# A change to a kernel

A Trainium2 kernel in raw Bass. Each change is traced through the code before it is run; then its result is given, and at the end why.

## The inputs

From the reference program:

~~~python
D_MODEL = 1024
BATCH = 1
SEQ = 256
DEPTH = 1
N_HEADS = 8
N_KV_HEADS = 2
HEAD_DIM = 64
WINDOW = 128
BLOCK = 128
ATTN_Q = N_HEADS * HEAD_DIM
ATTN_KV = N_KV_HEADS * HEAD_DIM
N_BUCKETS = 32
MAX_EXACT = N_BUCKETS // 2
MAX_DISTANCE = 128
GM_WIDTH = 512
GM_GROUPS = 4
GM_GROUP_DIM = GM_WIDTH // GM_GROUPS
GM_CHUNK = 128
IN_WIDTH = ATTN_Q + 2 * ATTN_KV + 2 * GM_WIDTH + 2 * D_MODEL
N_GROUPS = 4
EXPERTS_PER_GROUP = 8
N_EXPERTS = N_GROUPS * EXPERTS_PER_GROUP
TOP_K = 2
D_EXPERT = 512
MOE_BLOCK = 128
EPS = 1e-6
NEG = -1e30
DEPTH_2 = 2
CHUNK = 64
CONV_CH = 512
CONV_WIDTH = 3
GLA_HEADS = 4
GLA_DK = 64
GLA_DV = 128
GLA_KW = GLA_HEADS * GLA_DK
GLA_VW = GLA_HEADS * GLA_DV
GATE_RANK = 16
GATE_NORMALIZER = 16.0
GATE_LOG_MIN = -1.0
MIX_WIDTH = CONV_CH + GLA_VW
IN_WIDTH_2 = 3 * CONV_CH + 2 * GLA_KW + 2 * GLA_VW + GATE_RANK
D_FF = 2816
N_EXPERTS_2 = 8
D_FF_EXPERT = 2816
N_DENSE = (DEPTH_2 + 1) // 2
N_MOE = DEPTH_2 // 2
LN_EPS = 1e-5
RMS_EPS = 1e-6
def setup_inputs(seed=0):
    out = dict(first_inputs(seed))
    for name, value in second_inputs(seed + 1).items():
        if name != "x":
            out[name + "_2"] = value
    return out
def setup_inputs(seed=0):
    import zlib
    import numpy as np
    out = dict(_drawn_inputs(seed))
    spreads = {}
    factors = {'sinks': 4.456,
     'gm_ln_g': 3.038,
     'gm_ln_b': 2.764,
     'b_router_g': 8.0,
     'b_router_e': 3.885,
     'gk_b_2': 7.548,
     'gla_norm_w_2': 5.591}
    for name, (base, spread) in spreads.items():
        noise = np.random.default_rng([zlib.crc32(name.encode()), seed]).standard_normal(out[name].shape)
        drawn = base * np.exp(spread * noise) if base else spread * noise
        out[name] = jnp.asarray(drawn.astype(out[name].dtype))
    for name, factor in factors.items():
        out[name] = (out[name] * factor).astype(out[name].dtype)
    return out
~~~

## The kernel

This version passes the check below. Parts that the changes do not touch are left out, as marked.

~~~python
from contextlib import ExitStack
import math
import numpy as np
import concourse.bass as bass
from concourse import mybir
F32 = mybir.dt.float32
I32 = mybir.dt.int32
ALU = mybir.AluOpType
ACT = mybir.ActivationFunctionType
AX = mybir.AxisListType.X
P = 128
HALF = 64
D = 1024
KD = D // P
T = 256
TT = T // P
CH = 512
# ... lines 18 to 20 left out
HEADS, HD, GROUP_HEADS = 8, 64, 4
QUAD = 4
ATTN_SCALE = HD ** -0.5
BUCKETS, MAX_EXACT, MAX_DISTANCE = 32, 16, 128
NEG = -1e30
RMS_EPS = 1e-6
LN_EPS = 1e-5
NG, EG = 4, 8
NE1 = NG * EG
F1 = 512
NE2 = 8
# ... lines 32 to 34 left out
UNITS = F2 // CH
# ... lines 36 to 41 left out
ADA_CHUNKS = 6 * D // CH
SIDE1 = (0, 1, 2, 3, 0, 1, 2)
SIDE2 = (0, 1, 2, 3, 0, 1, 2, 3, 0)
UP_BANKS = (7, 3)
GH, DK, DV, CK = 4, 64, 128, 64
GK_DIV, GK_MIN = 16.0, -1.0
ALPHA = 4.0 ** 0.25
SH1, SC1, G1, SH2, SC2, G2 = range(6)
# ... lines 50 to 59 left out
        self.sem, self.n = sem, 0
class Ring:
# ... lines 62 to 68 left out
    def loop(self, n, body):
        base, loads = self.seq, list(self.loads)
        per = 16 * (body // SLOTS)
# ... lines 72 to 77 left out
def build(nc, a, out):
    with ExitStack() as ctx:
        def sb(name, shape, dt=F32):
            return ctx.enter_context(nc.sbuf_tensor(name, shape, dt))
        def sem(name):
            return ctx.enter_context(nc.semaphore(name))
        ring = sb("ring", [P, SLOTS, SLOT])
        x = sb("x", [P, TT, D])
        hT = sb("hT", [P, KD, T])
        tok = sb("tok", [P, TT, D])
        gB = sb("gB", [P, 2, D])
        rowB = sb("rowB", [P, 2, D])
        arena = sb("arena", [P, 13824])
        ident = sb("ident", [P, P])
# ... lines 92 to 113 left out
        stat = sb("stat", [P, 128])
        newton = sb("newton", [P, 24])
        rt = sb("rt", [P, 320])
        vecC = rt[0:7 * KD, 0:P]
        rev = sb("rev", [P, NE1])
# ... lines 119 to 124 stand in the diff
        strict = sb("strict", [P, P])
        band_mask = sb("band_mask", [P, 2, P])
# ... lines 127 to 139 left out
        pT = view(0, 6, CH)
        prob = view(3072, 6, CH)
# ... lines 142 to 147 stand in the diff
        gaT = view(9728, KD, T)
        gbT = view(11776, KD, T)
# ... lines 150 to 153 left out
        reached = [gB[:, i // 2, i % 2 * CH:(i % 2 + 1) * CH] for i in range(4)] + \
                  [hT[:, 2 * i:2 * i + 2, :].rearrange("p a b -> p (a b)") for i in range(4)]
# ... lines 156 to 187 left out
        y_slot = view(6144, D)
# ... lines 189 to 191 left out
        yT = view(7936, KD, CAP2)
        ada_w = view(3072, 2, KD, CH)
        ada_part = view(11264, 2, CH)
        ps = ctx.enter_context(nc.psum_tensor("ps", [P, 8, CH], F32))
        ring_full = [sem(f"ring_full{i}") for i in range(SLOTS)]
        ring_free = sem("ring_free")
        gate_piece = [sem(f"gate_piece{i}") for i in range(PIECES)]
        up_block = sem("up_block")
        down_piece = [sem(f"down_piece{i}") for i in range(PIECES)]
        tail_full = {n: sem(f"tail_{n}") for n in ("gate", "up", "down")}
        unit_free, tail_free = sem("unit_free"), sem("tail_free")
        v_full, v_free, a_full, a_free = sem("v_full"), sem("v_free"), sem("a_full"), sem("a_free")
        PH = [{n: sem(f"{n}_{ph}") for n in ("gate_full", "up_full", "silu_done", "hid_ready", "y_free", "y_full",
# ... lines 205 to 210 stand in the diff
        got_layer, got_gains = sem("got_layer"), sem("got_gains")
        stored = sem("stored")
        consts_step, first_consts, masks_ready, consts_ready = (
            sem(s) for s in ("consts_step", "first_consts", "masks_ready", "consts_ready"))
        got_rel, got_sinks = sem("got_rel"), sem("got_sinks")
        dist_ready, reached_ready = sem("dist_ready"), sem("reached_ready")
        act_step = sem("act_step")
        quads_ready = sem("quads_ready")
# ... lines 219 to 222 left out
        S = {s: Count(sem(s)) for s in names}
        H = {s: c.sem for s, c in S.items()}
        silu_c, exps_done, sink_exp, gk_e, gk_l, router_exp = (
            sem(s) for s in ("silu_c", "exps_done", "sink_exp", "gk_e", "gk_l", "router_exp"))
# ... lines 227 to 229 left out
        def slot(s, kt, cols):
            return ring[:, s, 0:kt * cols].rearrange("p (k n) -> p k n", k=kt)
        MOE1_SEQ = ADA_CHUNKS + 8 + 4 + 9
        FFN_SEQ = MOE1_SEQ + 3 * NE1 + 3 + 8
# ... lines 234 to 236 left out
        gate_w, up_w = slot(moe2_slot(0), KD, CH), slot(moe2_slot(1), KD, CH)
        down_w = slot(moe2_slot(2), CH // P, D)
        tail_gate_w = ring[:, moe2_slot(3), 0:KD * TAIL].rearrange("p (k n) -> p k n", k=KD)
        tail_up_w = ring[:, moe2_slot(3), KD * TAIL:2 * KD * TAIL].rearrange("p (k n) -> p k n", k=KD)
# ... lines 241 to 246 stand in the diff
        A_HT = [A_FIRST - 4 - 3, A_FIRST + 24]
# ... lines 248 to 250 left out
        def _(sp):
            r = Ring()
            def load(parts):
                s, _, free = r.take(len(parts))
                if free is not None:
                    sp.wait_ge(ring_free, free)
# ... lines 257 to 337 left out
            def load_unit(e, c0, waits):
# ... lines 339 to 347 left out
                for f in range(PIECES):
                    sp.wait_ge(*waits(PIECES + 1 + f))
                    sp.dma_start(down_w[:, f:f + 1, :], down[:, f:f + 1, :]).then_inc(down_piece[f], 16)
            def load_tail(e, waits):
                c0 = UNITS * CH
                sp.wait_ge(*waits[0])
                sp.dma_start(tail_gate_w, expert_cols(wg, e, c0, TAIL)).then_inc(tail_full["gate"], 16)
                sp.wait_ge(*waits[1])
                sp.dma_start(tail_up_w, expert_cols(wu, e, c0, TAIL)).then_inc(tail_full["up"], 16)
                sp.wait_ge(*waits[2])
                sp.dma_start(tail_down_w, expert_rows(wd, e, c0, TAIL)).then_inc(tail_full["down"], 16)
# ... lines 359 to 365 left out
            with sp.Fori(1, NE2) as e:
# ... lines 367 to 375 stand in the diff
            def const(ins, wait=True):
                n[0] += 1
                ins.then_inc(consts_step, 1)
                if wait:
                    pool.wait_ge(consts_step, n[0])
            const(pool.memset(ident[:, :], 0.0))
            const(pool.affine_select(out=ident[:, :], in_=ident[:, :], compare_op=ALU.not_equal, fill=1.0, base=0,
                                     pattern=[[-1, P]], channel_multiplier=1), wait=False)
            const(pool.memset(ones[:, :], 1.0), wait=False)
# ... lines 385 to 393 left out
            const(pool.memset(starts[:, 0:1], -3e38), wait=False)
# ... lines 395 to 397 left out
            for base, fill in ((0, 1.0), (1, -1.0)):
                const(pool.affine_select(out=stepwise[:, :, :], in_=stepwise[:, :, :], compare_op=ALU.not_equal, fill=fill,
                                         base=base, pattern=[[0, QUAD], [-1, BUCKETS]], channel_multiplier=1))
# ... lines 401 to 413 left out
            const(pool.affine_select(out=chunk_triu[:, :], in_=chunk_triu[:, :], compare_op=ALU.is_ge, fill=0.0,
                                     base=0, pattern=[[1, P]], channel_multiplier=-1))
            const(pool.memset(chunk_triu[0:CK, CK:P], 0.0))
            const(pool.memset(chunk_tril[:, :], 1.0))
            const(pool.affine_select(out=chunk_tril[:, :], in_=chunk_tril[:, :], compare_op=ALU.is_ge, fill=0.0,
                                     base=-1, pattern=[[-1, P]], channel_multiplier=1))
            const(pool.memset(chunk_tril[CK:P, 0:CK], 0.0))
            const(pool.iota(iota[:, :], [[1, SL]], base=0, channel_multiplier=0, allow_small_or_imprecise_dtypes=True))
            const(pool.iota(rev[:, :], [[-1, NE1]], base=NE1, channel_multiplier=0, allow_small_or_imprecise_dtypes=True),
                  wait=False)
# ... lines 424 to 446 left out
        def _(act):
# ... lines 448 to 469 left out
            def group():
                act.wait_ge(a_full, na[0] + 1)
                na[0] += 1
                return 4 + (na[0] - 1) % 4
# ... lines 474 to 480 left out
            def sec(s, m=0):
                return modT[:, m, s * KD:(s + 1) * KD]
            def ada_copies(m, c0, c1):
                for c in range(c0, c1):
                    bank = group()
                    act.activation(ada_rows[m, c], ps[:, bank, :], ACT.Copy).then_inc(a_free, 1)
# ... lines 487 to 568 left out
            def tokens(spans):
                for t in range(TT):
                    for half in range(2):
                        bank = group()
                        dst, src = h_tok[:, t, half * CH:(half + 1) * CH], ps[:, bank, :]
                        if spans:
                            q = CH // KD
                            dst = h_tok[:, t, :].rearrange("p (k q) -> p q k", k=KD)[:, half * q:(half + 1) * q, :]
                            src = src.rearrange("p (q k) -> p q k", k=KD)
                        act.activation(dst, src, ACT.Copy).then_inc(a_free, 1)
            act.wait_ge(H["scale_ready"], 2)
            transposed(sec(SH2))
            tokens(True)
            act.wait_ge(H["router_logits"], 1)
            act.activation(rt[:, 96:104], rt[:, 80:88], ACT.Exp).then_inc(router_exp, 1)
            act.wait_ge(H["router_logits"], 2)
# ... lines 585 to 594 stand in the diff
                act.activation(gku, gku, ACT.Ln).then_inc(gk_l, 1)
                bank = group()
# ... lines 597 to 621 left out
        def _(dve):
            nv, nf = [0], [0]
            def step(ins, name="dve_step", wait=True):
                c = S[name]
                c.n += 1
                ins.then_inc(c.sem, 1)
                if wait:
                    dve.wait_ge(c.sem, c.n)
                return ins
            def group():
                nf[0] += 1
                dve.wait_ge(v_full, nf[0])
                nv[0] += 1
                return (nv[0] - 1) % 4
            def freed(ins):
                ins.then_inc(v_free, 1)
# ... lines 638 to 688 left out
            def compare(lo, hi):
                keys = CH // BUCKETS
# ... lines 691 to 697 left out
            def masked_bias(i):
# ... lines 699 to 702 left out
                for part in ((0,) if blk == 0 else (1, 0)):
                    at = blk * (2 - part) * P + c
                    ins = dve.tensor_tensor(bias[:, :, at:at + n], src, band_mask[:, part:part + 1, c:c + n]
                                            .to_broadcast([P, HEADS, n]), ALU.add)
                freed(ins)
            rows_got = 0
            def rstd(dst, src, mul, eps):
                n = src.shape[1]
                v, bits, t = (newton[:, 8 * i:8 * i + n] for i in range(3))
                step(dve.tensor_scalar(v, src, mul, eps, ALU.mult, ALU.add))
                step(dve.tensor_scalar(bits.bitcast(I32), v.bitcast(I32), 1, None, ALU.arith_shift_right))
                step(dve.tensor_scalar(dst.bitcast(I32), bits.bitcast(I32), -1.0, float(0x5f3759df),
                                       ALU.mult, ALU.add))
                for _ in range(3):
                    step(dve.tensor_tensor(t, dst, dst, ALU.mult))
                    step(dve.scalar_tensor_tensor(out=t, in0=t, scalar=-0.5, in1=v, op0=ALU.mult, op1=ALU.mult))
                    step(dve.scalar_tensor_tensor(out=dst, in0=t, scalar=1.5, in1=dst, op0=ALU.add, op1=ALU.mult))
# ... lines 720 to 736 left out
            def sec(s, m=0):
                return modT[:, m, s * KD:(s + 1) * KD]
# ... lines 739 to 746 left out
            def ada_columns(m, c0, c1):
                b = group()
                freed(dve.tensor_tensor(modT[:, m, 4 * c0:4 * c1], ps[:, b, 0:4 * (c1 - c0)],
                                        (colA, colB)[m][:, 4 * c0:4 * c1], ALU.add))
            ada_columns(0, 0, 2)
            ada_columns(0, 2, 4)
            dve.wait_ge(v_free, nv[0])
# ... lines 754 to 756 left out
            for g in range(2):
                b = group()
                freed(dve.tensor_copy(qT[:, 2 * g:2 * g + 2, :], bank2(b)))
            b = group()
            freed(dve.tensor_copy(kT, ps[:, b, 0:T]))
            b = group()
            freed(dve.tensor_copy(v_tok, ps[:, b, 0:T].rearrange("p (a b) -> p a b", a=2)))
            b = group()
# ... lines 765 to 770 stand in the diff
                for t in range(TT):
                    step(dve.tensor_tensor(v[:, t, :], v[:, t, :], g, ALU.mult))
                    if b is not None:
                        step(dve.tensor_tensor(v[:, t, :], v[:, t, :], b, ALU.add))
            def modulate(gain, shift, s_scale, s_shift, m):
                step(dve.tensor_scalar(scale_col[:, :], sec(s_scale, m), 1.0, None, ALU.add))
                if shift is None:
                    step(dve.tensor_copy(shift_col[:, :], sec(s_shift, m)))
# ... lines 779 to 783 left out
            def stats(v, t, i):
                at = 84 + 12 * t + 6 * i
                return dve.bn_stats(stat[:, at:at + 6], v[:, t, i * 512:(i + 1) * 512])
            def layer_norm(w, v, eps, done="dve_step"):
                m = w // 512
                for t in range(TT):
                    ins = dve.bn_aggr(stat[:, 108 + 2 * t:110 + 2 * t], stat[:, 84 + 12 * t:84 + 12 * t + 6 * m]
                                      .rearrange("p (a b) -> p a b", b=6))
                step(ins)
                step(dve.tensor_copy(stat[:, 80:82], stat[:, 108:112].rearrange("p (a b) -> p a b", b=2)[:, :, 1]))
                rstd(stat[:, 82:84], stat[:, 80:82], 1.0, eps)
                for t in range(TT):
                    step(dve.tensor_scalar(v[:, t, :], v[:, t, :], stat[:, 108 + 2 * t:109 + 2 * t],
                                           stat[:, 82 + t:83 + t], ALU.subtract, ALU.mult), done, wait=t == TT - 1)
# ... lines 798 to 835 left out
            for blk in range(2):
                ins = dve.tensor_tensor(stat[:, 48 + 8 * blk:56 + 8 * blk], sinkB[:, :],
# ... lines 838 to 863 left out
            for g in range(4):
                b = group()
                freed_wait(dve.tensor_tensor(gaT[:, 2 * g:2 * g + 2, :], gaT[:, 2 * g:2 * g + 2, :], bank2(b), ALU.mult))
                ins = dve.tensor_tensor(gaT[:, 2 * g:2 * g + 2, :], gaT[:, 2 * g:2 * g + 2, :],
# ... lines 868 to 877 left out
            def normed_sum(t, half, bank, gate):
                cols = slice(half * CH, (half + 1) * CH)
# ... lines 880 to 947 left out
            def ada_sums(c):
# ... lines 949 to 952 left out
                for k in range(KD):
# ... lines 954 to 956 left out
                    else:
                        ins = dve.scalar_tensor_tensor(out=part, in0=src, scalar=csT[:, 1, k:k + 1],
# ... lines 959 to 966 left out
            def dense_sum(q, downs, e, weight):
                dve.wait_ge(*downs)
                for t in range(TT):
                    for half in range(2):
                        dst = tok[:, t, half * CH:(half + 1) * CH]
                        ins = dve.scalar_tensor_tensor(out=dst, in0=ps[:, 2 * t + half, :], scalar=weight(t),
# ... lines 973 to 977 left out
            def side(q, banks, i, k):
                dve.wait_ge(q["side_full"], i * len(banks) + (len(banks) + k + 1))
                return banks[k]
            def side_free(q, banks, ins, i, k):
                ins.then_inc(q["side_free"], 1)
                dve.wait_ge(q["side_free"], i * len(banks) + (len(banks) + k + 1))
# ... lines 984 to 993 left out
            def dispatched(q, banks, i, k, width):
                for c in range(2):
# ... lines 996 to 1007 stand in the diff
                                                    .rearrange("p (a b) -> p a b", a=TT)), i, k)
# ... lines 1009 to 1013 left out
            def first_slots(q, cap):
                width = EPG1 * cap
# ... lines 1016 to 1018 left out
                dve.memset(stat[:, 127:128], 0.0).then_inc(q["y_free"], 1)
                with dve.Fori(0, NE1 // 2) as i:
                    slot_product(q, i, 2, 0, F1 // P * cap)
                    combined(q, SIDE1, i, 0)
                    picked(q, SIDE1, i, 4, width)
                    build_picks(q, i + 1, EPG1, cap)
                    slot_product(q, i, 2, 1, F1 // P * cap)
# ... lines 1026 to 1034 stand in the diff
                    dve.wait_ge(q["side_full"], j + 1)
                    dve.tensor_copy(hT[:, 2 * j:2 * j + 2, :], ps[:, j, :].rearrange("p (k n) -> p k n", k=2))\
                       .then_inc(q["side_free"], 1)
                with dve.Fori(0, NE1 // 2) as i:
                    for j in range(per):
# ... lines 1040 to 1045 stand in the diff
                    return [slot_of[:, t, bass.ds(g, 1)] for t in range(TT)]
                def build_pick(g):
# ... lines 1048 to 1060 left out
                def slotted(i):
                    for half in range(2):
                        b = side(q, SIDE2, i, half)
                        side_free(q, SIDE2, dve.tensor_copy(y_slot[0:cap, half * CH:(half + 1) * CH], ps[0:cap, b, :]),
                                  i, half)
                build_pick(0)
                build_pickw(0)
# ... lines 1068 to 1073 stand in the diff
                        for h in range(2):
                            product(i * (UNITS + 1) + u + 1, i * halves + u * 2 + (h + 1), h * 2 * cap, 2 * cap,
# ... lines 1076 to 1078 left out
                    combined(q, SIDE2, i, 2)
                    picked(q, SIDE2, i, 6, cap)
                    build_pickw(i + 1)
# ... lines 1082 to 1099 stand in the diff
                    first_slots(PH[0], CAP1)
                with dve.Else():
                    first_all(PH[0])
            def second_experts():
                flag = dve.value_load(fits[0:1, 1:2], min_val=0, max_val=1)
                with dve.If(flag == 1):
                    second_slots(PH[2], CAP2)
# ... lines 1107 to 1126 stand in the diff
                b = group()
                freed_wait(dve.tensor_copy(glT, ps[0:16, b, 0:T]))
                step(dve.memset(stat[:, 124:125], 0.0), "glow_ready", wait=False)
                rows_got += 16 if layer == 0 else 32
                dve.wait_ge(got_rows, rows_got)
                dve.wait_ge(a_free, A_MIX[layer] + 2)
                affine(x, rowB[:, 0, :], None if layer == 0 else rowB[:, 1, :])
                step(dve.memset(stat[:, 121:122], 0.0), "rows_used")
                for dst in (q2T, k2T, k_tok):
                    b = group()
                    freed_wait(dve.tensor_copy(dst, bank2(b)))
                b = group()
                dve.wait_ge(got_layer, 64 * (layer + 1))
                freed_wait(dve.tensor_tensor(gk, bank2(b), gkbB[:, :].unsqueeze(1).to_broadcast([P, 2, T]), ALU.add))
# ... lines 1141 to 1154 left out
                step(dve.scalar_tensor_tensor(out=q2T, in0=q2T, scalar=DK ** -0.5, in1=ebT, op0=ALU.mult, op1=ALU.mult),
                     wait=False)
# ... lines 1157 to 1163 left out
                for c in range(3):
# ... lines 1165 to 1167 left out
                    else:
                        for f in range(2):
                            ins = dve.scalar_tensor_tensor(out=state[:, c, f, :], in0=state[:, c - 1, f, :],
# ... lines 1171 to 1191 left out
                for tap in range(3):
                    for c in range(4):
# ... lines 1194 to 1197 left out
                        else:
                            ins = dve.scalar_tensor_tensor(out=conv[:, c, :], in0=src, scalar=w, in1=conv[:, c, :],
# ... lines 1200 to 1222 left out
                def gain_x():
                    nonlocal rows_got
                    rows_got += 32
                    dve.wait_ge(got_rows, rows_got)
                    affine(x, rowB[:, 0, :], rowB[:, 1, :])
                    step(dve.memset(stat[:, 121:122], 0.0), "rows_used")
# ... lines 1229 to 1234 left out
                if layer == 0:
# ... lines 1236 to 1247 left out
                    layer_norm(D, x, LN_EPS, "x_normed")
                    dve.wait_ge(ada_cols, ADA_CHUNKS)
# ... lines 1250 to 1256 stand in the diff
                    step(dve.tensor_tensor(rt[:, 16:18], m2, m1, ALU.subtract), wait=False)
                    step(dve.memset(rt[:, 18:32], 0.0), "router_logits", wait=False)
                    step(dve.tensor_tensor(chosen_by[:, :, 0:NE2], r2(160, 8), r2(176, 8), ALU.add), "chosen_ready",
                         wait=False)
                    dve.wait_ge(router_exp, 3)
                    e2 = rt[:, 32:34]
# ... lines 1263 to 1265 left out
                    step(dve.tensor_tensor(r2(160, 8), r2(160, 8), w1.unsqueeze(2).to_broadcast([P, 2, 8]), ALU.mult))
                    step(dve.tensor_tensor(r2(176, 8), r2(176, 8), w2.unsqueeze(2).to_broadcast([P, 2, 8]), ALU.mult))
                    step(dve.tensor_tensor(combine[:, :, 0:8], r2(160, 8), r2(176, 8), ALU.add))
# ... lines 1269 to 1283 stand in the diff
            nv, na = [0], [0]
            owed = [0]
            owed_to = [ring_free]
            def mm(*args, **kw):
                ins = pe.matmul(*args, **kw)
                if owed[0]:
                    ins.then_inc(owed_to[0], owed[0])
                    owed[0] = 0
                    return None
                return ins
# ... lines 1294 to 1303 left out
            def gv_():
                if nv[0] >= 4:
                    pe.wait_ge(v_free, nv[0] - 3)
                nv[0] += 1
                return (nv[0] - 1) % 4
# ... lines 1309 to 1329 left out
            def ada_product(m, c):
                s = take()
                bank = ga_()
                for half in range(2):
                    for g in range(4):
                        k = 4 * half + g
                        last = mm(ps[32 * g:32 * g + 32, bank, :], csT[:, m, k:k + 1].to_broadcast([P, 32]),
                                  slot(s, KD, CH)[:, k, :], start=(half == 0), stop=(half == 1))
                last.then_inc(a_full, 1)
                free()
                row_group[m, c] = na[0]
            def ada_turn(m, c, bank, at):
                pe.wait_ge(a_free, row_group[m, c])
                for f in range(4):
                    for h in range(2):
                        lo = f * P + h * HALF
                        last = mm(ps[h * HALF:(h + 1) * HALF, bank, at + f:at + f + 1], ada_rows[m, c][:, lo:lo + HALF],
                                  quad_sum[:, :], start=True, stop=True)
                return last
# ... lines 1349 to 1368 left out
            def feature_major(w, rhs, tiles, bank, cols=lambda f: f * P, kt=KD, m=P):
                for i, f in enumerate(tiles):
                    for k in range(kt):
                        last = mm(ps[0:m, bank, i * T:(i + 1) * T], w[:, k, cols(f):cols(f) + m], rhs(k),
                                         start=(k == 0), stop=(k == kt - 1))
                return last
# ... lines 1375 to 1379 left out
            def h_rhs(k):
# ... lines 1381 to 1405 left out
            pe.wait_ge(v_free, nv[0])
# ... lines 1407 to 1411 left out
            ada_turn(0, 1, bank, 4).then_inc(v_full, 1)
            ada_product(0, 2)
            spread(8, 16)
            ada_product(0, 3)
            bank = gv_()
            ada_turn(0, 2, bank, 0)
            ada_turn(0, 3, bank, 4).then_inc(v_full, 1)
            pe.wait_ge(consts_ready, 1)
            pe.wait_ge(H["tokens_normed"], 1)
# ... lines 1421 to 1439 stand in the diff
            free()
            pe.wait_ge(got_gains, 112)
# ... lines 1442 to 1447 stand in the diff
            free()
            s = take()
            for t in range(TT):
                token_major(h_lhs, slot(s, KD, CH), t, 0, CH, ga_()).then_inc(a_full, 1)
            free()
            for part in range(2):
                turned = gv_()
                for c in range(2):
# ... lines 1456 to 1459 left out
                    for g in range(2):
                        feature_major(slot(s, KD, CH), h_rhs, (2 * g, 2 * g + 1), ga_()).then_inc(a_full, 1)
# ... lines 1462 to 1476 left out
            ada_turn(1, 1, bank, 4).then_inc(v_full, 1)
            ada_product(1, 2)
            ada_product(1, 3)
            gates(0)
            pe.wait_ge(H["qkv_ready"], 1)
            for g in range(6):
                nh = 4 if g < 2 else 2
                h0 = 4 * g if g < 2 else 2 * (g - 2)
# ... lines 1485 to 1494 stand in the diff
            ada_turn(1, 3, bank, 4).then_inc(v_full, 1)
            pe.wait_ge(H["yb_ready"], 1)
            s = take()
            for g in range(4):
                feature_major(slot(s, 4, D), lambda k: guT[:, k, :], (2 * g, 2 * g + 1), gv_(), kt=4).then_inc(v_full, 1)
            free()
            ada_product(1, 4)
            for g in range(6):
                pe.wait_ge(H["probs_ready"], g + 1)
                transposes(lambda j: prob[:, g, j * P:(j + 1) * P], 4, P, gv_()).then_inc(v_full, 1)
            for blk in range(2):
                pe.wait_ge(H["pT_ready"], 2 + 4 * blk)
                bank = gv_()
                for hd in range(HEADS):
                    base, kv = HD * (hd % 2), hd // GROUP_HEADS
                    dst = ps[base:base + HD, bank, (hd // 2) * P:(hd // 2 + 1) * P]
# ... lines 1511 to 1544 left out
            def router(w, n):
                bank = gv_()
                for t in range(TT):
                    for k in range(KD):
                        for half in range(2):
                            c0 = t * P + half * HALF
# ... lines 1551 to 1572 left out
            def ada_columns(c):
                pe.wait_ge(ada_step, KD * (c + 1))
                for f in range(4):
                    for h in range(2):
                        lo = f * P + h * HALF
                        last = mm(ps[h * HALF:(h + 1) * HALF, 6, 4 * c + f:4 * c + f + 1],
                                  ada_part[:, c % 2, lo:lo + HALF], ones[:, 0:1], start=True, stop=True)
                last.then_inc(ada_cols, 1)
# ... lines 1581 to 1674 left out
            def first_slots(q, at, cap):
                width, kf = EPG1 * cap, F1 // P
# ... lines 1677 to 1798 left out
            def find_slots(layer, ne):
# ... lines 1800 to 1806 left out
                bank = gv_()
                mm(ps[:, bank, 0:ne], strict[:, :], chosen_by[:, 0, 0:ne], start=True, stop=True)
                for at, m1 in ((ne, strict), (2 * ne, ones)):
                    mm(ps[:, bank, at:at + ne], ones[:, :], chosen_by[:, 0, 0:ne], start=True, stop=False)
                    last = mm(ps[:, bank, at:at + ne], m1[:, :], chosen_by[:, 1, 0:ne], start=False, stop=True)
                last.then_inc(v_full, 1)
# ... lines 1813 to 1828 stand in the diff
                def features():
                    s = take()
                    for g in range(2):
                        feature_major(slot(s, KD, CH), h_rhs, (2 * g, 2 * g + 1), gv_()).then_inc(v_full, 1)
                    free()
                s = take()
                w = slot(s, KD, CH)
                for g in range(2):
                    feature_major(w, h_rhs, (2 * g, 2 * g + 1), gv_()).then_inc(v_full, 1)
# ... lines 1838 to 1864 left out
                for par in range(2):
                    base, bank = DK * par, gv_()
# ... lines 1867 to 1884 left out
                for par in range(2):
                    base, bank = DK * par, gv_()
                    for t in range(TT):
                        for f in range(2):
                            at = (2 * t + f) * P
                            hd = 2 * f + par
# ... lines 1891 to 1909 left out
                banks = [[ga_() for _ in cuts] for t in range(TT)]
# ... lines 1911 to 1986 left out
~~~

## The check

Each version is built for the chip and then run in the instruction-level simulator with its race detector on. The run must end, and the outputs must be finite and agree with the reference within bounds. A version can fail by a data race, a semaphore race, a deadlock, NaN or inf, wrong values, a read of memory that it has not written, or a refusal by the build. The simulator fills memory that was never written with NaN and refuses most reads of bytes that still belong to an earlier tile.

## Change 1, to the kernel above

~~~diff
--- before.py
+++ after.py
@@ -119,6 +119,7 @@
         combine = sb("combine", [P, TT, NE1 + EPG1])
         slot_of = sb("slot_of", [P, TT, NE1 + EPG1])
         chosen_by = sb("chosen_by", [P, TT, NE1])
+        gate_col = sb("gate_col", [P, KD])
         fits = sb("fits", [P, 2], I32)
         iota = sb("iota", [P, SL])
         ones = sb("ones", [P, P])
@@ -142,6 +143,7 @@
         qT = view(6144, 4, T)
         yaT = view(6144, 4, T)
         kT = view(7168, T)
+        kT_other = rt[:, 0:T]
         v_tok = view(7424, TT, P)
         gv = view(7680, TT, 512)
         guT = view(8704, 4, T)
@@ -205,6 +207,7 @@
                                              "side_full", "side_free", "pick_ready")}
               for ph in ("moe1", "ffn", "moe2")]
         ada_step, ada_cols, cleared = (sem(s) for s in ("ada_step", "ada_cols", "cleared"))
+        x_summed, x_gained, tile_ready = sem("x_summed"), sem("x_gained"), sem("tile_ready")
         ada_full = [sem(f"ada_full{i}") for i in range(2)]
         got_x, got_vec, got_pos, got_spatial, got_router, got_rows = (
             sem(s) for s in ("got_x", "got_vec", "got_pos", "got_spatial", "got_router", "got_rows"))
@@ -241,6 +244,7 @@
         tail_down_w = slot(moe2_slot(4), TAIL // P, D)
         C_IN2 = [(1536, 2048), (0, 512), (2048, 2560), (512, 1024), (1024, 1536), (2560, 3072)]
         SPREAD_GROUP = [2 + i + 2 * (i >= 8) for i in range(16)]
+        ROWS_LN2 = 32 + 16 + 4 * 32 - 32
         A_GV = 4 + 2 + 4 + 16
         A_GB = A_GV + 2 * ADA_CHUNKS - 8
         A_FIRST = 2 + 12 + 2 + 4 + 2 * ADA_CHUNKS + 16
@@ -367,9 +371,10 @@
                 load_unit(e, 0, lambda j: (unit_free, e * (FREES * UNITS) + (j + 1 - FREES)))
                 load_tail(e, [(tail_free, e * 2 - 1), (tail_free, e * 2), (PH[2]["y_full"], e)])
                 more_units(e)
-            sp.wait_ge(H["x_ready"], 1)
-            sp.dma_start(out[0].rearrange("(t p) d -> p t d", p=P), x[:, :, :]).then_inc(stored, 16)
-            sp.wait_ge(stored, 16)
+            for t in range(TT):
+                sp.wait_ge(tile_ready, t + 1)
+                sp.dma_start(out[0][t * P:(t + 1) * P, :], x[:, t, :]).then_inc(stored, 16)
+            sp.wait_ge(stored, 16 * TT)
         @block.gpsimd
         def _(pool):
             n = [0]
@@ -585,10 +590,11 @@
             act.activation(rt[:, 312:314], rt[:, 310:312], ACT.Exp).then_inc(router_exp, 1)
             act.wait_ge(H["mix_ready"], 1)
             first_experts()
-            ada_copies(1, 9, ADA_CHUNKS)
             for layer in range(2):
                 act.wait_ge(H["scale_ready"], 3 + 2 * layer)
                 transposed(shift_col)
+                if layer == 0:
+                    ada_copies(1, 9, ADA_CHUNKS)
                 act.wait_ge(H["gk_abs"], layer + 1)
                 act.activation(gku, gku, ACT.Exp).then_inc(gk_e, 1)
                 act.wait_ge(H["gk_exp1"], layer + 1)
@@ -765,6 +771,8 @@
             freed(dve.tensor_copy(colC[:, :, :], ps[:, b, 0:7 * KD].rearrange("p (a b) -> p a b", a=7)))
             masked_bias(2)
             masked_bias(3)
+            b = group()
+            freed(dve.tensor_copy(kT_other, ps[:, b, 0:T]))
             dve.wait_ge(v_free, nv[0])
             step(dve.memset(stat[:, 123:124], 0.0), "qkv_ready", wait=False)
             def affine(v, g, b):
@@ -996,12 +1004,14 @@
                     b = side(q, banks, i, k + c)
                     side_free(q, banks, dve.tensor_copy(xT[:, 4 * c:4 * c + 4, 0:width],
                                                         ps[:, b, 0:4 * width].rearrange("p (a b) -> p a b", a=4)), i, k + c)
-            def combined(q, banks, i, k):
+            def combined(q, banks, i, k, last=False):
                 for c in range(4):
                     t, half = c // 2, c % 2
                     b = side(q, banks, i, k + c)
-                    dst = tok[:, t, half * CH:(half + 1) * CH]
+                    dst = x[:, t, half * CH:(half + 1) * CH]
                     side_free(q, banks, dve.tensor_tensor(dst, dst, ps[:, b, :], ALU.add), i, k + c)
+                    if last:
+                        stats(x, t, half)
             def picked(q, banks, i, k, width):
                 b = side(q, banks, i, k)
                 side_free(q, banks, dve.tensor_copy(pickT[0:width, :, :], ps[0:width, b, 0:TT * P]
@@ -1026,9 +1036,17 @@
                     dispatched(q, SIDE1, i, 5, width)
                     dve.wait_ge(ring_free, i * 6 + (MOE1_SEQ + 6))
                     for half in range(2):
-                        ins = dve.tensor_copy(y_slot[0:width, half * CH:(half + 1) * CH], ps[0:width, 4 + half, :])
+                        cols = slice(half * CH, (half + 1) * CH)
+                        ins = dve.tensor_tensor(y_slot[0:width, cols], ps[0:width, 4 + half, :], gB[0:width, 1, cols], ALU.mult)
                     ins.then_inc(q["y_free"], 1)
                 combined(q, SIDE1, NE1 // 2, 0)
+            def gated_tok(q, n, done):
+                dve.wait_ge(q["y_free"], n)
+                for t in range(TT):
+                    dve.tensor_tensor(tok[:, t, :], tok[:, t, :], gB[:, 1, :], ALU.mult).then_inc(x_summed, 1)
+                    dve.wait_ge(x_summed, done + 2 * t + 1)
+                    dve.tensor_tensor(x[:, t, :], x[:, t, :], tok[:, t, :], ALU.add).then_inc(x_summed, 1)
+                dve.wait_ge(x_summed, done + 2 * TT)
             def first_all(q):
                 per = 2 * F1 // FU
                 for j in range(4):
@@ -1040,6 +1058,24 @@
                         dense_product(q, i, per, j, j // 2, j % 2)
                     for a_ in range(2):
                         dense_sum(q, (ring_free, i * 6 + (MOE1_SEQ + 5 + a_)), i * 2 + a_, weight_of(i * 2 + a_))
+                gated_tok(q, NE1, 0)
+            def gained_x():
+                dve.wait_ge(got_rows, ROWS_LN2)
+                n = 0
+                for one, two, op in ((rowB[:, 0, :], None, ALU.mult), (rowB[:, 1, :], ALPHA, ALU.add)):
+                    for t in range(TT):
+                        if two is None:
+                            ins = dve.tensor_tensor(x[:, t, :], x[:, t, :], one, op)
+                        else:
+                            dve.wait_ge(x_gained, t + 1)
+                            ins = dve.tensor_tensor(x[:, t, :], x[:, t, :], one, op)
+                        ins.then_inc(x_gained, 1)
+                for t in range(TT):
+                    dve.wait_ge(x_gained, TT + t + 1)
+                    ins = dve.tensor_scalar(x[:, t, :], x[:, t, :], ALPHA, None, ALU.mult)
+                    ins.then_inc(x_gained, 1)
+                dve.wait_ge(x_gained, 3 * TT)
+                dve.memset(stat[:, 124:125], 0.0).then_inc(H["rows_used"], 1)
             def second_slots(q, cap):
                 halves = 2 * UNITS + 1
                 def place_of(g):
@@ -1068,6 +1104,7 @@
                 dve.memset(stat[:, 126:127], 0.0).then_inc(q["side_free"], 7)
                 dispatched(q, SIDE2, -1, 7, cap)
                 dve.memset(stat[:, 127:128], 0.0).then_inc(q["y_free"], 1)
+                gained_x()
                 with dve.Fori(0, NE2) as i:
                     build_pick(i + 1)
                     with dve.Fori(0, UNITS) as u:
@@ -1082,18 +1119,24 @@
                     dispatched(q, SIDE2, i, 7, cap)
                     dve.wait_ge(q["y_full"], i + 1)
                     for half in range(2):
-                        ins = dve.tensor_copy(yT[:, 4 * half:4 * half + 4, :],
-                                              ps[:, 4 + half, 0:4 * cap].rearrange("p (a b) -> p a b", a=4))
+                        ks = slice(4 * half, 4 * half + 4)
+                        ins = dve.tensor_tensor(yT[:, ks, :], ps[:, 4 + half, 0:4 * cap].rearrange("p (a b) -> p a b", a=4),
+                                                gate_col[:, ks].unsqueeze(2).to_broadcast([P, 4, cap]), ALU.mult)
                     ins.then_inc(q["y_free"], 1)
                     dve.wait_ge(q["y_free"], i * 2 + 2)
                     dve.memset(ps[:, 4:6, 0:4 * cap], 0.0).then_inc(q["y_free"], 1)
                 slotted(NE2)
-                combined(q, SIDE2, NE2, 2)
+                combined(q, SIDE2, NE2, 2, True)
             def second_all(q):
+                gained_x()
                 with dve.Fori(0, NE2) as i:
                     for j in range(S2):
                         dense_product(q, i, S2, j, j // 2, j % 2)
                     dense_sum(q, (q["y_full"], i + 1), i, weight_of(i))
+                gated_tok(q, NE2, 0)
+                for t in range(TT):
+                    for half in range(2):
+                        stats(x, t, half)
             def first_experts():
                 flag = dve.value_load(fits[0:1, 0:1], min_val=0, max_val=1)
                 with dve.If(flag == 1):
@@ -1107,20 +1150,14 @@
                 with dve.Else():
                     second_all(PH[2])
             first_experts()
-            def gated_ffn(keep):
-                for t in range(TT):
-                    step(dve.tensor_tensor(tok[:, t, :], tok[:, t, :], gB[:, 1, :], ALU.mult))
-                    step(dve.scalar_tensor_tensor(out=x[:, t, :], in0=x[:, t, :], scalar=keep, in1=tok[:, t, :],
-                                                  op0=ALU.mult, op1=ALU.add))
-            gated_ffn(1.0)
             ins = rms(x)
             step(ins, "x_normed", wait=False)
             step(dve.memset(stat[:, 126:127], 0.0), "x_normed")
-            ada_columns(1, 8, ADA_CHUNKS)
-            dve.wait_ge(v_free, nv[0])
             for layer in range(2):
                 if layer == 0:
                     modulate(colC[:, 0, :], None, SC1, SH1, 1)
+                    ada_columns(1, 8, ADA_CHUNKS)
+                    dve.wait_ge(v_free, nv[0])
                 else:
                     modulate(colC[:, 3, :], colC[:, 4, :], SC1, SH1, 2)
                 step(dve.memset(stat[:, 123:124], 0.0), "gate_cols", wait=False)
@@ -1250,7 +1287,9 @@
                     step(dve.tensor_tensor(modT[:, 2, :], ps[:, 6, 0:48], colB[:, 48:96], ALU.add))
                     dve.memset(stat[:, 122:123], 0.0).then_inc(PH[1]["y_free"], 1)
                 else:
-                    gain_x()
+                    assert rows_got + 32 == ROWS_LN2
+                    rows_got += 32
+                    step(dve.tensor_scalar(gate_col[:, :], sec(G2, 2), 1.0, None, ALU.add))
                     b = group()
                     freed_wait(dve.tensor_copy(r2(0, 8), ps[:, b, 0:16].rearrange("p (a b) -> p a b", a=2)))
                     top2(r2(0, 8), r2(160, 8), r2(176, 8), m1, m2, sc2, NE2)
@@ -1269,15 +1308,22 @@
                     slots(1, NE2, CAP2, EPG2)
                     dve.wait_ge(cleared, 7)
                     step(dve.memset(stat[:, 120:121], 0.0), "mix_ready")
+                    S["rows_used"].n += 1
                     second_experts()
-                    gated_ffn(ALPHA)
                     for t in range(TT):
-                        for half in range(2):
-                            ins = stats(x, t, half)
+                        ins = dve.bn_aggr(stat[:, 108 + 2 * t:110 + 2 * t], stat[:, 84 + 12 * t:96 + 12 * t]
+                                          .rearrange("p (a b) -> p a b", b=6))
                     step(ins)
-                    layer_norm(D, x, LN_EPS)
-                    gain_x()
-                    step(dve.memset(stat[:, 121:122], 0.0), "x_ready")
+                    rows_got += 32
+                    dve.wait_ge(got_rows, rows_got)
+                    for t in range(TT):
+                        step(dve.scalar_tensor_tensor(out=x[:, t, :], in0=x[:, t, :], scalar=stat[:, 108 + 2 * t:109 + 2 * t],
+                                                      in1=rowB[:, 0, :], op0=ALU.subtract, op1=ALU.mult), wait=False)
+                    step(dve.tensor_copy(stat[:, 80:82], stat[:, 108:112].rearrange("p (a b) -> p a b", b=2)[:, :, 1]))
+                    rstd(stat[:, 82:84], stat[:, 80:82], 1.0, LN_EPS)
+                    for t in range(TT):
+                        dve.scalar_tensor_tensor(out=x[:, t, :], in0=x[:, t, :], scalar=stat[:, 82 + t:83 + t],
+                                                 in1=rowB[:, 1, :], op0=ALU.mult, op1=ALU.add).then_inc(tile_ready, 1)
         @block.tensor
         def _(pe):
             r = Ring()
@@ -1421,19 +1467,12 @@
             token_transposes(tok)
             hT_ready(1)
             s = take()
-            w = slot(s, KD, CH)
             for g in range(2):
-                bank = gv_()
-                for i in range(2):
-                    for k in range(KD):
-                        for half in range(2):
-                            c0 = half * GROUP_HEADS * HD + (2 * g + i) * HD
-                            last = mm(ps[half * HALF:(half + 1) * HALF, bank, i * T:(i + 1) * T], w[:, k, c0:c0 + HD],
-                                      hT[:, k, :], start=(k == 0), stop=(k == KD - 1))
-                last.then_inc(v_full, 1)
+                feature_major(slot(s, KD, CH), h_rhs, (2 * g, 2 * g + 1), gv_()).then_inc(v_full, 1)
             free()
             s = take()
             feature_major(slot(s, KD, T), h_rhs, (0,), gv_()).then_inc(v_full, 1)
+            key_group = nv[0]
             bank = gv_()
             token_major(h_lhs, slot(s, KD, T), 0, P, T, bank)
             token_major(h_lhs, slot(s, KD, T), 1, P, T, bank, at=P).then_inc(v_full, 1)
@@ -1442,6 +1481,12 @@
             pe.transpose(ps[:, gv_(), 0:7 * KD], vecC, ident[0:7 * KD, 0:7 * KD]).then_inc(v_full, 1)
             look_up(2)
             look_up(3)
+            pe.wait_ge(v_free, key_group)
+            bank = gv_()
+            for half in range(2):
+                other = (1 - half) * HALF
+                last = mm(ps[half * HALF:(half + 1) * HALF, bank, 0:T], ident[:, other:other + HALF], kT, start=True, stop=True)
+            last.then_inc(v_full, 1)
             s = take()
             for g in range(2):
                 feature_major(slot(s, KD, CH), h_rhs, (2 * g, 2 * g + 1), ga_()).then_inc(a_full, 1)
@@ -1485,10 +1530,11 @@
                 bank = gv_()
                 for i in range(nh):
                     hd = h0 + i
-                    base, j = HD * (hd // GROUP_HEADS), hd % GROUP_HEADS
+                    base, j = HD * (hd % 2), hd // 2
+                    keys_of = kT if hd % 2 == hd // GROUP_HEADS else kT_other
                     q0, keys = (0, P) if g < 2 else (P, T)
                     last = mm(ps[:, bank, i * keys:(i + 1) * keys], qT[base:base + HD, j, q0:q0 + P],
-                                     kT[base:base + HD, 0:keys], start=True, stop=True)
+                              keys_of[base:base + HD, 0:keys], start=True, stop=True)
                 last.then_inc(v_full, 1)
             bank = gv_()
             ada_turn(1, 2, bank, 0)
@@ -1813,16 +1859,17 @@
             find_slots(0, NE1)
             pe.wait_ge(H["mix_ready"], 1)
             first_experts()
-            ada_product(1, 9)
-            bank = gv_()
-            ada_turn(1, 8, bank, 0)
-            ada_product(1, 10)
-            ada_product(1, 11)
-            for c in range(9, ADA_CHUNKS):
-                last = ada_turn(1, c, bank, 4 * (c - 8))
-            last.then_inc(v_full, 1)
             for layer in range(2):
                 token_transposes(x, 1 + 4 * layer)
+                if layer == 0:
+                    ada_product(1, 9)
+                    bank = gv_()
+                    ada_turn(1, 8, bank, 0)
+                    ada_product(1, 10)
+                    ada_product(1, 11)
+                    for c in range(9, ADA_CHUNKS):
+                        last = ada_turn(1, c, bank, 4 * (c - 8))
+                    last.then_inc(v_full, 1)
                 hT_ready(3 + 2 * layer)
                 pe.wait_ge(got_layer, 64 * (layer + 1))
                 feature_major(glow_w, h_rhs, (0,), gv_(), cols=lambda f: 0, m=16).then_inc(v_full, 1)
~~~

### Trace

1. Hunks in order.
- Allocations: `gate_col` [P, KD], 32 bytes per partition; `kT_other = rt[:, 0:T]`; semaphores `x_summed`, `x_gained`, `tile_ready`; the constant `ROWS_LN2`.
- SP: the output store is split into two tiles gated by `tile_ready`.
- ACT: `ada_copies(1, 9, ADA_CHUNKS)` moves behind `transposed(shift_col)` of layer 0.
- DVE, attention: one more v group copies into `kT_other`.
- DVE, experts: `combined` adds into `x` and optionally calls `stats`; `y_slot` and `yT` are gated as they leave PSUM; `gated_tok` and `gained_x` are new; `gated_ffn` goes.
- DVE, tail: `gain_x` of layer 1 becomes `gained_x`; the final norm is rewritten.
- PE: q uses plain `feature_major`; a swap of the key halves is added; score matmuls use `hd % 2` and `hd // 2`; the last ada products move behind the transposes.

2. Does `kT_other` overwrite `vecC`, which is `rt[0:56, 0:P]`? PE transposes `vecC` into a v group, then runs `look_up(2)`, `look_up(3)` and the key swap. DVE takes its groups in that order: two q, kT, v_tok, colC, two biases, then `kT_other`. Its `group()` waits for `v_full` of the swap, issued after the transpose. PE matmuls complete in program order, so `vecC` has been read. Closed.

3. Is kT complete before the swap reads it? `key_group = nv[0]` is taken just after the kT group, and `pe.wait_ge(v_free, key_group)` needs every group up to kT freed. `ident[:, other:other + HALF]` selects rows `other..other+63`, so output half 0 gets kT rows 64-127 and half 1 gets rows 0-63. The operands are full-K SBUF and the output is 64 partitions at 0 or 64, which is legal. `dve.wait_ge(v_free, nv[0])` precedes `qkv_ready`, so the scores see the copy. Closed.

4. Score values: q tile j holds head 2j on partitions 0-63 and 2j+1 on 64-127. Head 1 has kv 0, base 64: `1 % 2 == 0` is false, so it uses `kT_other` rows 64-127, which are kT rows 0-63. Head 5 has kv 1, base 64 and uses kT. Head 4 has base 0 and uses `kT_other` rows 0-63, the old rows 64-127. The values are right.

5. Where do the score matmuls land? The bank is taken once per group: `bank = gv_()`, then `ps[:, bank, i * keys:(i + 1) * keys]` for each i. Before, `base = HD * (hd // GROUP_HEADS)`:
- g=0, heads 0-3: base 0 throughout.
- g=1, heads 4-7: base 64 throughout.
- g=2, heads 0,1: 0,0. g=5, heads 6,7: 64,64.
In each group the bank received writes from one row tile only.
After, `base = HD * (hd % 2)`:
- g=0, heads 0-3: 0, 64, 0, 64, into columns 0, 128, 256, 384 of one bank.
- g=3, heads 2,3: 0, 64, into columns 0 and 256 of one bank.
- g=5, heads 6,7: 0, 64.
Each operand has K=64, so base 0 and base 64 are different row tiles, and all outputs cover partitions 0-127, hence the same four quadrants.

6. Does program order on PE keep these apart? The Trainium skill's TensorE page says matmuls in different row groups run concurrently, starting a few ns apart, though they complete in program order. Its PSUM page says different row tiles may not access one bank at the same time, that software must synchronise them, and that two TensorE writes from different row tiles of one tiling mode into one bank × quadrant collide. In g=0 the matmuls of heads 0 and 1 follow each other with no wait; only `last.then_inc(v_full, 1)` ends the group. Nothing orders them. The GLA code takes `base, bank = DK * par, gv_()`, a separate bank for each row tile. The suspicion holds: a PSUM bank conflict in all six groups.

7. Moved ada block. PE: four transposes, then products 9-11, then turns. ACT: `transposed`, then three copies. The a order matches. DVE runs `modulate` first, which needs only sections 0 and 1 of `modT[:, 1]` (chunks 0-3), then `ada_columns(1, 8, ADA_CHUNKS)`, matching the v group ahead of glow. ACT waits for `scale_ready` from `modulate`, which waits for no later PE work. No cycle is visible. `A_HT` has its uses left out.

8. `gained_x`: `x_gained` reaches 1, 2 in the first pass; the second waits 1, 2 and raises to 3, 4; the third waits 3, 4; the end waits 6. The result is ALPHA·(x·row0 + row1). `rows_used` rises only after that, and `S["rows_used"].n += 1` keeps the count. Rows: 112 + 32 = 144 = 32 + 16 + 128 - 32, so the assert holds if `rows_got` is 112; some of its lines are left out.

9. Gating: `y_slot` rows are slots and columns features, so `gB[0:width, 1, cols]` fits. `gate_col` is by feature (p, k), as is `yT`. Whether the gate in `gB` is 1 + G2 rests on left-out lines. `x_summed` starts from 0 in both `gated_tok` calls, which is weak only if both dense branches run.

10. Final norm: the last `combined(..., True)` ends with `stats(x, 1, 1)`, which writes stat 102:108 with no increment. Next comes `dve.bn_aggr` for t=0, then t=1 reading 96:108. Before, `step(ins)` waited after the last stats. The Trainium skill says the DVE drain does not make a same-engine read-after-write safe, though one intervening op removed the staleness it measured. The t=0 aggregate intervenes here, but no wait orders the pair: a second unordered access, of the same class and later in the run.

11. Store: the two `tile_ready` increments sit on the final writes of each x tile, and SP waits t+1, then `stored` 32. Closed.

12. Weighing: the first fault met is step 5's mixing of row tiles 0 and 64 in one bank, present in the attention scores on every schedule. Step 10's missing wait comes later and points to the same class. What remains open is whether the detector treats overlapping row tiles of one engine as a conflict. The forecast is a race, as a PSUM bank conflict.

Verdict before the run: it fails with a data race (chance of passing: 32 in 100).

### Result

The version failed with a data race.

~~~text
PsumBankConflict: PSUM bank conflict (core 0): PE WRITE(ps) and the earlier PE WRITE(ps) both use PSUM bank 0, partitions 0-31, and nothing orders them: the earlier instruction is PE instruction #715 and engine PE is only synchronized with PE instructions through #702. PSUM collision: two Tensor Engine matmuls from different row tiles (stationary operands at SBUF partitions 0 and 64, tiling mode 64x128) write the same PSUM bank quadrant (partitions 0-127 and 0-127) without ordering. The PE array runs different row tiles of one tiling mode concurrently; on trn2 this is NRT error 1004 (PSUM_COLLISION) at 4 or more fp32 columns per matmul and silently wrong sums at 1-2 columns.
Prior Instruction I-4194 :  PE Matmult wait:S[v_free]>=25 out=[dt.float32@ps_set:[[4096, 128], [1, 128]]] in=[dt.float32@arena_set+7168:[[13824, 64], [1, 128]], dt.float32@arena_set+6144:[[13824, 64], [1, 128]]] start_tensor_calc=True stop_tensor_calc=True tile_size=(64, 128) tile_position=(0, 0) 
Current Instruction I-4195 :  PE Matmult out=[dt.float32@ps_set+128:[[4096, 128], [1, 128]]] in=[dt.float32@rt_set+20480:[[320, 64], [1, 128]], dt.float32@arena_set+890880:[[13824, 64], [1, 128]]] start_tensor_calc=True stop_tensor_calc=True tile_size=(64, 128) tile_position=(64, 0) 
~~~

## Trying a fix

Step 5 found this fault: PE #715 (I-4194) is head 0, `kT` at row tile 0; I-4195 is head 1, `kT_other` at row tile 64, both in bank 0. PE must wait once between the tiles of each group. Step 10's unordered `stats` needs a wait too.

~~~diff
--- before.py
+++ after.py
@@ -209,4 +209,5 @@
         ada_step, ada_cols, cleared = (sem(s) for s in ("ada_step", "ada_cols", "cleared"))
         x_summed, x_gained, tile_ready = sem("x_summed"), sem("x_gained"), sem("tile_ready")
+        score_turn = sem("score_turn")
         ada_full = [sem(f"ada_full{i}") for i in range(2)]
         got_x, got_vec, got_pos, got_spatial, got_router, got_rows = (
@@ -1311,4 +1312,5 @@
                     S["rows_used"].n += 1
                     second_experts()
+                    step(dve.memset(stat[:, 121:122], 0.0))
                     for t in range(TT):
                         ins = dve.bn_aggr(stat[:, 108 + 2 * t:110 + 2 * t], stat[:, 84 + 12 * t:96 + 12 * t]
@@ -1529,5 +1531,8 @@
                 h0 = 4 * g if g < 2 else 2 * (g - 2)
                 bank = gv_()
-                for i in range(nh):
+                for i in [*range(0, nh, 2), *range(1, nh, 2)]:
+                    if i == 1:
+                        last.then_inc(score_turn, 1)
+                        pe.wait_ge(score_turn, g + 1)
                     hd = h0 + i
                     base, j = HD * (hd % 2), hd // 2
~~~

Even heads go first; the last of them raises `score_turn`, and PE waits for g + 1 before the odd heads. Columns still follow `i`, so readers see the same layout. An owed increment would fall on head 0, while head 2 carries the first turn. The step after `second_experts()` orders `stats` before `bn_aggr`. Risks are one more semaphore and a later fault in the large change that the first one hid. Chance of passing: 77 in 100.

The patched version passed the check.

The pass confirms that one wait between row tiles 0 and 64 in each score group closes the conflict, in the simulator only; the patched version was not run on a chip. The patch cures the fault, giving up overlap between the tiles. "PE must wait once" is too strong: separate banks would also do. That an owed increment falls on head 0 rests on left-out lines. The wait after `second_experts()` was not tested alone. `gated_tok(q, NE2, 0)` remains to be mended: after `first_all`, its `x_summed` waits are already met.

## Why change 1 failed

The rule comes from the message and agrees with the Trainium skill's PSUM page: two TensorE writes from different row tiles of one tiling mode may not use one PSUM bank and quadrant at once, and software must order them. Before the change, `base = HD * (hd // GROUP_HEADS)` protected these lines, since each score group filled its bank from a single row tile.

A chip would be harmed: the PSUM page gives error 1004 at 4 or more fp32 columns, and these matmuls write 128 or 256.

The trace in hindsight. One detail of step 7 is wrong: PE does not run products 9-11 and then the turns, since `ada_turn(1, 8, bank, 0)` stands between `ada_product(1, 9)` and `ada_product(1, 10)`; the order of the a groups is as the step says. Steps 5 and 6 decided the case and hold. The result settles the doubt in step 12: the detector does treat overlapping row tiles of PE as a conflict.

Step 10's unordered access was not shown by any run: the first failure came earlier, and the patched version already has a step between the last `stats` and `bn_aggr`.

Step 2 rests on the left-out bodies of `look_up` and `masked_bias`, step 7 on that of `token_transposes`; steps 8 and 9 say what they leave open.

To carry over. When a change alters which SBUF partitions a matmul with K below 128 starts from, list the start partition of every matmul that writes the same PSUM bank. Two different row tiles of one tiling mode in one bank and quadrant need a wait or an explicit drain between them, or separate banks, even at disjoint columns.
